# A change to a kernel

A Trainium2 kernel in Tile for eight cores. Each change is traced through the code before it is run; then its result is given, and at the end why.

## The inputs

From the reference program:

~~~python
D_MODEL = 1024
BATCH = 1
SEQ = 512
DEPTH = 1
CHUNK = 64
EPS = 1e-6
LRU_WIDTH = D_MODEL
LRU_HEADS = 8
LRU_HEAD_DIM = LRU_WIDTH // LRU_HEADS
LRU_CONV = 4
LRU_C = 8.0
CONV_WIDTH = D_MODEL
CONV_GROUPS = 8
CONV_K = 3
N_BRANCHES = 2
IN_COLS = 2 * LRU_WIDTH + 3 * CONV_WIDTH + N_BRANCHES * D_MODEL
PEER_HEADS = 8
PEER_NKEYS = 128
PEER_N = PEER_NKEYS * PEER_NKEYS
PEER_DKEY = 256
PEER_HALF = PEER_DKEY // 2
PEER_TOPK = 16
PEER_BLOCK = 128
kernel_name = "hybrid_rglru_shortconv_peer"
_drawn_inputs = setup_float32
def setup_float32(seed: int = 0) -> dict:
    key = jax.random.key(0)
    ks = jax.random.split(key, 20)
    f = jnp.float32
    L = DEPTH
    def nrm(k, shape, scale):
        return jax.random.normal(k, shape, f) * scale
    x = nrm(ks[0], (BATCH, SEQ, D_MODEL), 1.0)
    norm1_g = 1.0 + nrm(ks[1], (L, D_MODEL), 0.02)
    w_in = nrm(ks[2], (L, D_MODEL, IN_COLS), D_MODEL ** -0.5)
    conv_a_w = nrm(ks[3], (L, LRU_CONV, LRU_WIDTH), LRU_CONV ** -0.5)
    conv_a_b = nrm(ks[4], (L, LRU_WIDTH), 0.01)
    w_a = nrm(ks[5], (L, LRU_HEADS, LRU_HEAD_DIM, LRU_HEAD_DIM), LRU_HEAD_DIM ** -0.5)
    b_a = nrm(ks[6], (L, LRU_WIDTH), 0.01)
    w_x = nrm(ks[7], (L, LRU_HEADS, LRU_HEAD_DIM, LRU_HEAD_DIM), LRU_HEAD_DIM ** -0.5)
    b_x = nrm(ks[8], (L, LRU_WIDTH), 0.01)
    a_init = jax.random.uniform(ks[9], (L, LRU_WIDTH), f, 0.9, 0.999)
    sig = a_init ** (1.0 / LRU_C)
    lru_lambda = jnp.log(sig) - jnp.log1p(-sig)
    conv_b_w = nrm(ks[10], (L, CONV_K, CONV_WIDTH), CONV_K ** -0.5)
    w_out = nrm(ks[11], (L, D_MODEL, D_MODEL), D_MODEL ** -0.5)
    norm2_g = 1.0 + nrm(ks[12], (L, D_MODEL), 0.02)
    peer_wq = nrm(ks[13], (L, D_MODEL, PEER_HEADS * PEER_DKEY), D_MODEL ** -0.5)
    peer_subkeys = nrm(ks[14], (L, PEER_HEADS, 2, PEER_NKEYS, PEER_HALF), PEER_HALF ** -0.5)
    peer_u = nrm(ks[15], (L, PEER_N, D_MODEL), D_MODEL ** -0.5)
    peer_v = nrm(ks[16], (L, PEER_N, D_MODEL), PEER_HEADS ** -0.5)
    final_g = 1.0 + nrm(ks[17], (D_MODEL,), 0.02)
    return {"x": x, "norm1_g": norm1_g, "w_in": w_in, "conv_a_w": conv_a_w, "conv_a_b": conv_a_b,
            "w_a": w_a, "b_a": b_a, "w_x": w_x, "b_x": b_x, "lru_lambda": lru_lambda,
            "conv_b_w": conv_b_w, "w_out": w_out, "norm2_g": norm2_g, "peer_wq": peer_wq,
            "peer_subkeys": peer_subkeys, "peer_u": peer_u, "peer_v": peer_v, "final_g": final_g}
def setup_float32(seed=0):
    import zlib
    import numpy as np
    out = dict(_drawn_inputs(seed))
    spreads = {}
    factors = {'b_a': 51.297, 'b_x': 38.198, 'final_g': 8.238}
    for name, (base, spread) in spreads.items():
        noise = np.random.default_rng([zlib.crc32(name.encode()), seed]).standard_normal(out[name].shape)
        drawn = base * np.exp(spread * noise) if base else spread * noise
        out[name] = __import__('jax').numpy.asarray(drawn.astype(out[name].dtype))
    for name, factor in factors.items():
        out[name] = (out[name] * factor).astype(out[name].dtype)
    return out
def setup_inputs():
    return {k: jnp.asarray(v).astype(jnp.bfloat16) for k, v in setup_float32(0).items()}
~~~

## The kernel

This version passes the check below.

~~~python
from concourse import mybir
import concourse.bass as bass
from concourse.masks import make_identity
BF = mybir.dt.bfloat16
F32 = mybir.dt.float32
U32 = mybir.dt.uint32
A = mybir.AluOpType
AF = mybir.ActivationFunctionType
AX = mybir.AxisListType
GROUPS = [list(range(8))]
EPS = 1e-6
def input_shard_spec():
    a = ("core_a", "core_b", "hbm")
    return {
        "conv_a_w": (None, None, a),
        "conv_a_b": (None, a),
        "w_a": (None, a, None, None),
        "b_a": (None, a),
        "w_x": (None, a, None, None),
        "b_x": (None, a),
        "lru_lambda": (None, a),
        "conv_b_w": (None, None, a),
        "peer_wq": (None, None, a),
        "peer_subkeys": (None, a, None, None, None),
        "peer_u": (None, a, None),
        "peer_v": (None, a, None),
    }
def kernel(tc, ins, outs):
    nc = tc.nc
    pid = nc.sync.partition_id()
    out = outs[0][0]
    E = mybir.EngineType
    with tc.sbuf_pool(name="sb", bufs=1) as sb, tc.psum_pool(name="ps", bufs=1) as ps:
        mgr = [sb.tile([128, 8, 32], BF, name=f"mgr{h}") for h in range(2)]
        xall = [sb.tile([128, 8, 8, 32], BF, name=f"xall{h}") for h in range(2)]
        pk = [sb.tile([128, 96], BF, name=f"pk{h}") for h in range(2)]
        gt = [sb.tile([128, 8, 256], BF, name=f"gt{m}") for m in range(4)]
        orx = [sb.tile([128, 1024], BF, name=f"orx{m}") for m in range(3)]
        orl = [sb.tile([128, 512], BF, name=f"orl{d}") for d in range(2)]
        fin = [sb.tile([128, 1024], BF, name=f"fin{m}") for m in range(4)]
        shared = [t[:] for t in mgr + xall + pk + gt + orx + orl + fin]
        with tc.collective(replica_groups=GROUPS, shared_outs=shared, sems=19) as cc:
            sems = list(cc.sems)
            def send(dst, src, **how):
                sem = sems.pop(0)
                inc = cc.remote_dma_broadcast_einops(dst, src, remote_sem=sem, **how)
                cc.wait_inc(sem, inc, acquire=[dst])
            K = dict(tc=tc, nc=nc, ins=ins, out=out, sb=sb, ps=ps, pid=pid, send=send, mgr=mgr,
                     xall=xall, pk=pk, gt=gt, orx=orx, orl=orl, fin=fin)
            with tc.manual_schedule(engines={E.PE, E.DVE, E.Activation, E.SP, E.Pool}):
                with tc.sbuf_pool(name="arena", bufs=1) as arena:
                    body(arena=arena, **K)
def rstd(nc, sb, nhalf, ms, p, name):
    r = sb.tile([128, 1], F32, name=name)
    nc.gpsimd.tensor_tensor(out=r[0:p], in0=ms, in1=nhalf[0:p, 0:1], op=A.pow)
    return r
class At:
    def __init__(self, arena, offset):
        self.arena, self.offset = arena, offset
    def tile(self, shape, dtype, name, bufs=1):
        n = {BF: 2, F32: 4, U32: 4}[dtype]
        for s in shape[1:]:
            n *= s
        n = (n + 31) // 32 * 32
        if not hasattr(self, "seen"):
            self.seen = {}
        if name not in self.seen:
            self.seen[name] = self.offset
            self.offset += n * bufs
        return self.arena.tile(shape, dtype, name=name, bufs=bufs, offset=self.seen[name])
def body(*, tc, nc, ins, out, sb, arena, ps, pid, send, mgr, xall, pk, gt, orx, orl, fin):
    V, S, T, P = nc.vector, nc.scalar, nc.tensor, nc.gpsimd
    ld = nc.sync.dma_start
    a_x, a_w, a_v, ea = At(arena, 0), At(arena, 16384), At(arena, 30720), At(arena, 63488)
    def mm_tile(name="mm", bufs=4):
        return ps.tile([128, 512], F32, name=name, bufs=bufs)
    def tp_tile():
        return ps.tile([128, 8, 128], BF, name="tp", bufs=2)
    lam = ea.tile([1, 128], BF, name="lam")
    nc.scalar.dma_start(out=lam[:], in_=ins["lru_lambda"][:, :])
    g1r = ea.tile([1, 1024], BF, name="g1r")
    nc.scalar.dma_start(out=g1r[:], in_=ins["norm1_g"][0:1, :])
    x = a_x.tile([128, 4, 1024], BF, name="x")
    xsrc = ins["x"][0].rearrange("(m p) d -> m p d", p=128)
    win = a_w.tile([128, 8, 7, 128], BF, name="win")
    wsrc = ins["w_in"][0].rearrange("(k p) (s c) -> s p k c", p=128, s=7)
    def ld_x(m):
        ld(out=x[:, m], in_=xsrc[m])
    def ld_w(s):
        ld(out=win[:, :, s], in_=wsrc[s][:, :, bass.ds(pid * 128, 128)])
    ld_x(0)
    ld_x(1)
    ld_w(0)
    ld_w(1)
    wa = ea.tile([128, 2, 128], BF, name="wa")
    ld(out=wa[:, 0], in_=ins["w_a"][0, 0])
    ld(out=wa[:, 1], in_=ins["w_x"][0, 0])
    ld_w(4)
    ld_x(2)
    ld_w(2)
    ld_x(3)
    for s in (3, 5, 6):
        ld_w(s)
    xo = ea.tile([64, 1024], BF, name="xo")
    for m in range(4):
        ld(out=xo[m * 16 : m * 16 + 16], in_=ins["x"][0][bass.ds(pid * 16 + m * 128, 16), :])
    wout = a_v.tile([128, 8, 1024], BF, name="wout")
    wo_src = ins["w_out"][0].rearrange("(k p) d -> p k d", p=128)
    for q in range(4):
        ld(out=wout[:, 2 * q : 2 * q + 2], in_=wo_src[:, 2 * q : 2 * q + 2])
    usrc = ins["peer_u"][0].rearrange("(e j) d -> j e d", j=128)
    ur = {}
    def ld_u(e):
        ur[e] = a_v.tile([128, 2, 1024], BF, name="ur", bufs=4)
        ld(out=ur[e][:], in_=usrc[:, 2 * e : 2 * e + 2])
    wq = sb.tile([128, 8, 256], BF, name="wq")
    sk = ea.tile([128, 2, 128], BF, name="sk")
    seen = sb.tile([1, 8], BF, name="seen")
    def hold(ap):
        ld(out=seen[:], in_=ap)
    rows = ea.tile([18, 128], BF, name="rows")
    ident = sb.tile([128, 128], BF, name="ident")
    make_identity(nc, ident[:])
    nhalf = sb.tile([128, 1], F32, name="nhalf")
    P.memset(nhalf[:], -0.5)
    P.dma_start(out=rows[0:4], in_=ins["conv_a_w"][0])
    P.dma_start(out=rows[4:5], in_=ins["conv_a_b"][:, :])
    P.dma_start(out=rows[5:6], in_=ins["b_a"][:, :])
    P.dma_start(out=rows[6:7], in_=ins["b_x"][:, :])
    P.dma_start(out=rows[7:10], in_=ins["conv_b_w"][0])
    P.dma_start(out=rows[10:18], in_=ins["norm2_g"][0].rearrange("(k p) -> k p", p=128))
    onesb = sb.tile([128, 128], BF, name="onesb")
    V.memset(onesb[:], 1.0)
    onesf = sb.tile([32, 128], F32, name="onesf")
    V.memset(onesf[:], 1.0)
    xap = ea.tile([128, 515], BF, name="xap")
    V.memset(xap[:, 0:3], 0.0)
    cvp = ea.tile([128, 514], BF, name="cvp")
    V.memset(cvp[:, 0:2], 0.0)
    lt = mm_tile()
    T.matmul(lt[:, 0:1], lhsT=lam[:], rhs=onesb[0:1, 0:1], start=True, stop=True)
    sp = ea.tile([128, 1], F32, name="sp")
    S.activation(sp[:], lt[:, 0:1], AF.Softplus, scale=-1.0)
    c4 = ea.tile([128, 1], F32, name="c4")
    V.tensor_scalar(out=c4[:], in0=sp[:], scalar1=-4.0, scalar2=None, op0=A.mult)
    g1 = ea.tile([128, 1024], BF, name="g1")
    for d in range(2):
        gp = mm_tile()
        T.matmul(gp[:], lhsT=onesb[0:1, :], rhs=g1r[:, d * 512 : d * 512 + 512], start=True,
                 stop=True)
        V.tensor_copy(g1[:, d * 512 : d * 512 + 512], gp[:])
    wt = mm_tile("va", 2)
    for _ in range(24):
        T.matmul(wt[:, 0:128], lhsT=onesb[:], rhs=onesb[:], start=True, stop=True)
    warm = ea.tile([128, 1], F32, name="warm")
    S.activation(warm[:], sp[:], AF.Exp, scale=-1.0)
    ss = ea.tile([128, 4], F32, name="ss")
    mse = ea.tile([128, 4], F32, name="mse")
    xT = a_x.tile([128, 8, 512], BF, name="xT")
    junk = ea.tile([128, 1024], BF, name="junk")
    xn, r1 = {}, {}
    def squares(m):
        S.activation(junk[:], x[:, m], AF.Square, accum_out=ss[:, m : m + 1])
        P.tensor_scalar(out=mse[:, m : m + 1], in0=ss[:, m : m + 1], scalar1=1.0 / 1024,
                        scalar2=EPS, op0=A.mult, op1=A.add)
        r1[m] = rstd(nc, ea, nhalf, mse[:, m : m + 1], 128, f"r1{m}")
    def scale(m):
        xn[m] = ea.tile([128, 1024], BF, name="xn", bufs=2)
        for d in (0, 512):
            V.scalar_tensor_tensor(out=xn[m][:, d : d + 512], in0=x[:, m, d : d + 512],
                                   scalar=r1[m][:], in1=g1[:, d : d + 512], op0=A.mult,
                                   op1=A.mult)
    flipped = {}
    def flip(m, eng):
        flipped[m] = []
        for d in (0, 4):
            tp = tp_tile()
            for k in range(4):
                T.transpose(tp[:, k], xn[m][:, (d + k) * 128 : (d + k) * 128 + 128], ident[:])
            flipped[m].append((tp, d))
        if eng is not None:
            flip_out(m, eng)
    def flip_out(m, eng):
        for tp, d in flipped[m]:
            dst = xT[:, d : d + 4, m * 128 : m * 128 + 128]
            (V.tensor_copy if eng is V else S.copy)(dst, tp[:, 0:4])
    def proj(s, h, acc):
        for k in range(8):
            T.matmul(acc, lhsT=win[:, k, s], rhs=xT[:, k, h * 256 : h * 256 + 256], start=k == 0,
                     stop=k == 7)
    def f32t(name):
        return ea.tile([128, 256], F32, name=name, bufs=1)
    def bft(name):
        return ea.tile([128, 256], BF, name=name, bufs=1)
    vec = sb.tile([128, 18], F32, name="vec")
    hb = ea.tile([128, 2], F32, name="hb")
    dg = ea.tile([128, 7, 128], BF, name="dg")
    def vectors():
        vt = tp_tile()
        T.transpose(vt[:, 0, 0:18], rows[:], ident[0:18, 0:18])
        V.tensor_copy(vec[:], vt[:, 0, 0:18])
        for q, col in enumerate((0, 1, 2, 3, 7, 8, 9)):
            V.tensor_scalar(out=dg[:, q], in0=ident[:], scalar1=vec[:, col : col + 1],
                            scalar2=None, op0=A.mult)
        V.tensor_scalar(out=hb[:], in0=vec[:, 5:7], scalar1=0.5, scalar2=None, op0=A.mult)
    hh = ea.tile([128, 512], F32, name="hh")
    W = [dict() for _ in range(2)]
    def lru_conv(h):
        w, c = W[h], h * 256
        acc = mm_tile()
        for q in range(4):
            T.matmul(acc[:, 0:256], lhsT=dg[:, q], rhs=xap[:, c + q : c + q + 256], start=q == 0,
                     stop=q == 3)
        w["xc"] = bft(f"xc{h}")
        S.activation(w["xc"][:], acc[:, 0:256], AF.Identity, bias=vec[:, 4:5])
    def lru_gates(h):
        lru_gates_mm(h)
        lru_gates_dve(h)
    def lru_gates_mm(h):
        w = W[h]
        acc = mm_tile()
        for q in range(2):
            T.matmul(acc[:, q * 256 : q * 256 + 256], lhsT=wa[:, q], rhs=w["xc"][:], start=True,
                     stop=True)
        w["tr"], w["ti"] = f32t(f"tr{h}"), f32t(f"ti{h}")
        S.activation(w["tr"][:], acc[:, 0:256], AF.Tanh, scale=0.5, bias=hb[:, 0:1])
        w["tl"], w["al"] = f32t(f"tl{h}"), f32t(f"al{h}")
        S.activation(w["tl"][:], w["tr"][:], AF.Tanh, scale=c4[:], bias=c4[:])
        S.activation(w["al"][:], w["tr"][:], AF.Exp, scale=c4[:], bias=c4[:])
        S.activation(w["ti"][:], acc[:, 256:512], AF.Tanh, scale=0.5, bias=hb[:, 1:2])
    def lru_gates_dve(h):
        w = W[h]
        w["a2"] = f32t(f"a2{h}")
        V.tensor_tensor(out=w["a2"][:], in0=w["al"][:], in1=w["al"][:], op=A.mult)
        V.scalar_tensor_tensor(out=w["a2"][:], in0=w["a2"][:], scalar=1.0, in1=w["tl"][:],
                               op0=A.add, op1=A.mult)
        w["ix"] = f32t(f"ix{h}")
        V.scalar_tensor_tensor(out=w["ix"][:], in0=w["ti"][:], scalar=1.0, in1=w["xc"][:],
                               op0=A.add, op1=A.mult)
    def lru_root(h):
        w = W[h]
        w["sq"] = f32t(f"sq{h}")
        S.activation(w["sq"][:], w["a2"][:], AF.Sqrt, scale=-1.0)
    def lru_scan(h):
        w, c = W[h], h * 256
        V.scalar_tensor_tensor(out=w["ix"][:], in0=w["sq"][:], scalar=0.25, in1=w["ix"][:],
                               op0=A.mult, op1=A.mult)
        V.tensor_tensor_scan(hh[:, c : c + 256], w["al"][:], w["ix"][:],
                             0.0 if h == 0 else hh[:, c - 1 : c], A.mult, A.add)
    pga = ps.tile([128, 512], F32, name="va", bufs=2)
    def gate_in(h):
        w, c = W[h], h * 256
        proj(1, h, pga[:, c : c + 256])
    def gate_poly(h):
        w, c = W[h], h * 256
        w["g3"], w["th"], w["ga"] = f32t(f"g3{h}"), f32t(f"th{h}"), f32t(f"ga{h}")
        V.tensor_copy(w["ga"][:], pga[:, c : c + 256])
        V.tensor_tensor(out=w["g3"][:], in0=w["ga"][:], in1=w["ga"][:], op=A.mult)
        V.tensor_scalar(out=w["g3"][:], in0=w["g3"][:], scalar1=0.044715, scalar2=1.0, op0=A.mult,
                        op1=A.add)
        V.tensor_tensor(out=w["g3"][:], in0=w["g3"][:], in1=w["ga"][:], op=A.mult)
    def gate_tanh(h):
        w = W[h]
        S.activation(w["th"][:], w["g3"][:], AF.Tanh, scale=0.7978845608028654)
    def gate_out(h):
        w = W[h]
        V.scalar_tensor_tensor(out=w["g3"][:], in0=w["th"][:], scalar=1.0, in1=w["ga"][:],
                               op0=A.add, op1=A.mult)
    def xa_in(h):
        acc = mm_tile()
        proj(0, h, acc[:, 0:256])
        S.copy(xap[:, 3 + h * 256 : 259 + h * 256], acc[:, 0:256])
    def cv_in(h):
        w, c = W[h], h * 256
        acc = mm_tile()
        proj(4, h, acc[:, 0:256])
        w["cb"] = bft(f"cb{h}")
        S.copy(w["cb"][:], acc[:, 0:256])
        acc = mm_tile()
        proj(2, h, acc[:, 0:256])
        V.tensor_tensor(out=cvp[:, 2 + c : 258 + c], in0=acc[:, 0:256], in1=w["cb"][:], op=A.mult)
    def cv_conv(h):
        w, c = W[h], h * 256
        w["py"] = mm_tile("va", 2) if h == 0 else mm_tile()
        for q in range(3):
            T.matmul(w["py"][:, 0:256], lhsT=dg[:, 4 + q], rhs=cvp[:, c + q : c + q + 256],
                     start=q == 0, stop=q == 2)
    def cv_out(h):
        w = W[h]
        acc = mm_tile()
        proj(3, h, acc[:, 0:256])
        w["bb"] = bft(f"bb{h}")
        S.copy(w["bb"][:], acc[:, 0:256])
        w["yb"] = f32t(f"yb{h}")
    def cv_mul(h):
        w = W[h]
        V.tensor_tensor(out=w["yb"][:], in0=w["py"][:, 0:256], in1=w["bb"][:], op=A.mult)
    def sig(h, s):
        w = W[h]
        acc = mm_tile()
        proj(s, h, acc[:, 0:256])
        w[s] = f32t(f"sg{s}{h}")
        S.activation(w[s][:], acc[:, 0:256], AF.Tanh, scale=0.5)
    def merge_a(h):
        w = W[h]
        V.scalar_tensor_tensor(out=w["g3"][:], in0=w[5][:], scalar=1.0, in1=w["g3"][:], op0=A.add,
                               op1=A.mult)
    def merge(h):
        w, c = W[h], h * 256
        V.scalar_tensor_tensor(out=w["yb"][:], in0=w[6][:], scalar=1.0, in1=w["yb"][:], op0=A.add,
                               op1=A.mult)
        V.tensor_tensor(out=w["g3"][:], in0=w["g3"][:], in1=hh[:, c : c + 256], op=A.mult)
        mg = ea.tile([128, 8, 32], BF, name="mg", bufs=2)
        V.tensor_tensor(out=mg[:].rearrange("p s (m i) -> p m s i", m=2),
                        in0=w["g3"][:].rearrange("p (m s i) -> p m s i", m=2, s=8),
                        in1=w["yb"][:].rearrange("p (m s i) -> p m s i", m=2, s=8), op=A.add)
        send(mgr[h][:], mg[:], rearrange="R p S f -> S p R f")
        hold(mg[0:1, 0, 0:8])
    uT = sb.tile([128, 8, 16, 128], BF, name="uT")
    def uflip(e, eng):
        tp = tp_tile()
        for k in range(8):
            T.transpose(tp[:, k], ur[e // 2][:, e % 2, k * 128 : k * 128 + 128], ident[:])
        (V.tensor_copy if eng is V else S.copy)(uT[:, :, e], tp[:])
    skT = sb.tile([128, 2, 128], BF, name="skT")
    def kflip():
        tp = tp_tile()
        for hf in range(2):
            T.transpose(tp[:, hf], sk[:, hf], ident[:])
        V.tensor_copy(skT[:], tp[:, 0:2])
    xoT = ea.tile([128, 8, 64], BF, name="xoT")
    def oflip():
        tp = tp_tile()
        for k in range(8):
            T.transpose(tp[:, k, 0:64], xo[:, k * 128 : k * 128 + 128], ident[0:64, 0:64])
        S.copy(xoT[:], tp[:, :, 0:64])
    hh2 = [sb.tile([128, 8, 32], BF, name=f"hh2{h}") for h in range(2)]
    g2b = vec[:, 10:18].unsqueeze(2).broadcast_to([128, 8, 32])
    def wo_mm(h):
        w = W[h]
        acc = mm_tile()
        w["wo"] = acc[:, 0:256].rearrange("p (k t) -> p k t", t=32)
        for k in range(8):
            for r in range(8):
                T.matmul(w["wo"][:, k], lhsT=wout[:, r, k * 128 : k * 128 + 128],
                         rhs=mgr[h][:, r], start=r == 0, stop=r == 7)
    a_ns = At(arena, 0), At(arena, 16384)
    def norm2(h):
        w = W[h]
        hT = a_ns[h].tile([128, 8, 32], F32, name=f"hT{h}")
        V.scalar_tensor_tensor(out=hT[:], in0=w["wo"], scalar=0.5,
                               in1=xoT[:, :, h * 32 : h * 32 + 32], op0=A.mult, op1=A.add)
        hsq = a_ns[h].tile([128, 8, 32], BF, name=f"hsq{h}")
        V.tensor_tensor(out=hsq[:], in0=hT[:], in1=hT[:], op=A.mult)
        hg = a_ns[h].tile([128, 8, 32], F32, name=f"hg{h}")
        V.tensor_tensor(out=hg[:], in0=hT[:], in1=g2b, op=A.mult)
        w["hT"], w["hsq"], w["hg"] = hT, hsq, hg
    def norm2_sum(h):
        w = W[h]
        hT, hsq = w["hT"], w["hsq"]
        sm = mm_tile()
        for k in range(8):
            T.matmul(sm[0:32, 0:1], lhsT=hsq[:, k], rhs=onesb[:, 0:1], start=k == 0, stop=k == 7)
        ms2 = a_ns[h].tile([32, 1], F32, name=f"ms2{h}")
        V.tensor_scalar(out=ms2[:], in0=sm[0:32, 0:1], scalar1=1.0 / 1024, scalar2=EPS,
                        op0=A.mult, op1=A.add)
        r2 = rstd(nc, ea, nhalf, ms2[:], 32, f"r2{h}")
        dr = a_ns[h].tile([32, 32], F32, name=f"dr{h}")
        V.tensor_scalar(out=dr[:], in0=ident[0:32, 0:32], scalar1=r2[0:32], scalar2=None,
                        op0=A.mult)
        w["dr"] = dr
    def norm2_out(h):
        w = W[h]
        hT, hg, dr = w["hT"], w["hg"], w["dr"]
        bc = mm_tile()
        T.matmul(bc[:, 0:32], lhsT=onesf[:], rhs=dr[:], start=True, stop=True)
        xs = a_ns[h].tile([128, 8, 32], BF, name=f"xs{h}")
        V.tensor_tensor(out=xs[:], in0=hg[:],
                        in1=bc[:, 0:32].unsqueeze(1).broadcast_to([128, 8, 32]), op=A.mult)
        send(xall[h][:].rearrange("p r k f -> p r (k f)"), xs[:].rearrange("p k f -> p (k f)"),
             repeat="R p f -> S p R f")
        hold(xs[0:1, 0, 0:8])
        V.tensor_copy(hh2[h][:], hT[:])
    qT = [sb.tile([128, 2, 2, 128], BF, name=f"qT{h}") for h in range(2)]
    def query(h):
        acc = mm_tile()
        for hf in range(2):
            o = acc[:, hf * 256 : hf * 256 + 256]
            for k in range(8):
                T.matmul(o, lhsT=wq[:, k, hf * 128 : hf * 128 + 128], rhs=xall[h][:, :, k, :],
                         start=k == 0, stop=k == 7)
        for hf in range(2):
            o = acc[:, hf * 256 : hf * 256 + 256]
            S.copy(qT[h][:, hf].rearrange("p m (r i) -> p m r i", i=16),
                   o.rearrange("p (r m i) -> p m r i", r=8, m=2))
    def scores(h):
        sc = mm_tile()[:].rearrange("p (m f n) -> p m f n", m=2, f=2)
        for m in range(2):
            for hf in range(2):
                T.matmul(sc[:, m, hf], lhsT=qT[h][:, hf, m], rhs=skT[:, hf], start=True, stop=True)
        return sc
    a_k = At(arena, 16384)
    def best16(rows):
        for s, t, x, rest in rows:
            V.max(t[:, 0:8], s)
        for s, t, x, rest in rows:
            V.match_replace(rest[:], t[:, 0:8], s, -3.0e38)
        for s, t, x, rest in rows:
            V.max_index(x[:, 0:8], t[:, 0:8], s)
        for s, t, x, rest in rows:
            V.max(t[:, 8:16], rest[:])
        for s, t, x, rest in rows:
            V.max_index(x[:, 8:16], t[:, 8:16], rest[:])
    def topk(h, sc):
        top = sb.tile([128, 2, 2, 16], F32, name="top", bufs=2)
        idx = sb.tile([128, 2, 2, 16], U32, name="idx", bufs=2)
        rows = [(sc[:, m, f], top[:, m, f], idx[:, m, f],
                 a_k.tile([128, 128], F32, name=f"rest{m}{f}")) for m in range(2)
                for f in range(2)]
        best16(rows)
        idf = sb.tile([128, 2, 2, 16], F32, name="idf", bufs=1)
        V.tensor_scalar(out=idf[:, :, 0], in0=idx[:, :, 0], scalar1=128.0, scalar2=None, op0=A.mult)
        V.tensor_copy(idf[:, :, 1], idx[:, :, 1])
        cand = sb.tile([128, 2, 64], F32, name="cand", bufs=1)
        code = sb.tile([128, 2, 64], F32, name="code", bufs=1)
        for dst, src in ((cand, top), (code, idf)):
            for lo, a0, na, nb in ((0, 0, 1, 16), (16, 1, 3, 8), (40, 4, 4, 4), (56, 8, 8, 1)):
                sh = [128, 2, na, nb]
                V.tensor_tensor(
                    out=dst[:, :, lo : lo + na * nb].rearrange("p m (a b) -> p m a b", b=nb),
                    in0=src[:, :, 0, a0 : a0 + na].unsqueeze(3).broadcast_to(sh),
                    in1=src[:, :, 1, 0:nb].unsqueeze(2).broadcast_to(sh), op=A.add)
        best = sb.tile([128, 2, 16], F32, name="best", bufs=1)
        pos = sb.tile([128, 2, 16], U32, name="pos", bufs=1)
        best16([(cand[:, m], best[:, m], pos[:, m],
                 a_k.tile([128, 64], F32, name=f"left{m}")) for m in range(2)])
        sh = [128, 2, 16]
        dl = sb.tile(sh, F32, name="dl", bufs=1)
        V.tensor_tensor(out=dl[:], in0=best[:], in1=best[:, :, 0:1].broadcast_to(sh),
                        op=A.subtract)
        th = sb.tile(sh, F32, name="th", bufs=1)
        return dict(dl=dl, th=th, pos=pos, code=code)
    def topk_exp(w):
        S.activation(w["th"][:], w["dl"][:], AF.Tanh, scale=0.5)
    def topk_codes(w):
        sh, pos, code, th = [128, 2, 16], w["pos"], w["code"], w["th"]
        posf = sb.tile(sh, F32, name="posf", bufs=1)
        V.tensor_copy(posf[:], pos[:])
        pc = sb.tile(sh, F32, name="pc", bufs=1)
        hit = a_k.tile([128, 2, 64], F32, name="hit", bufs=1)
        for k in range(16):
            for m in range(2):
                V.scalar_tensor_tensor(out=hit[:, m], in0=iot[:, 0:64, 0],
                                       scalar=posf[:, m, k : k + 1], in1=code[:, m],
                                       op0=A.is_equal, op1=A.mult,
                                       accum_out=pc[:, m, k : k + 1])
        pci = sb.tile([128, 2, 2, 16], U32, name="pci", bufs=1)
        ijg = sb.tile([128, 2, 3, 16], BF, name="ijg", bufs=2)
        V.tensor_copy(pci[:, 0], pc[:])
        V.tensor_scalar(out=pci[:, 1], in0=pci[:, 0], scalar1=127, scalar2=None,
                        op0=A.bitwise_and)
        V.tensor_scalar(out=pci[:, 0], in0=pci[:, 0], scalar1=7, scalar2=None,
                        op0=A.logical_shift_right)
        V.tensor_copy(ijg[:, :, 0:2].rearrange("p m c k -> p c m k"), pci[:])
        den = sb.tile(sh, F32, name="den", bufs=1)
        V.tensor_scalar(out=den[:], in0=th[:], scalar1=-1.0, scalar2=1.0, op0=A.mult, op1=A.add)
        rden = sb.tile(sh, F32, name="rden", bufs=1)
        V.reciprocal(rden[:], den[:])
        ex = sb.tile(sh, F32, name="ex", bufs=1)
        V.scalar_tensor_tensor(out=ex[:], in0=th[:], scalar=1.0, in1=rden[:], op0=A.add,
                               op1=A.mult)
        zz = sb.tile([128, 2], F32, name="zz", bufs=1)
        V.tensor_reduce(out=zz[:], in_=ex[:], axis=AX.X, op=A.add)
        rz = sb.tile([128, 2], F32, name="rz", bufs=1)
        V.reciprocal(rz[:], zz[:])
        V.tensor_tensor(out=ijg[:, :, 2], in0=ex[:], in1=rz[:].unsqueeze(2).broadcast_to(sh),
                        op=A.mult)
        return ijg
    def picks(h, ijg):
        tq = tp_tile()
        for m in range(2):
            for c in range(3):
                T.transpose(tq[0:16, m * 3 + c], ijg[:, m, c], ident[:])
        psd = sb.tile([16, 8, 6, 16], BF, name="psd", bufs=2)
        S.copy(psd[:].rearrange("p s c i -> p c s i"),
               tq[0:16, 0:6].rearrange("p c (s i) -> p c s i", i=16))
        send(pk[h][:], psd[:].rearrange("p s c i -> p s (c i)"),
             rearrange="R k S f -> S (R k) f")
    la = At(arena, 63488)
    onehot = {}
    def gates(m):
        ijg = pk[m // 2][:].rearrange("p (m c i) -> p m c i", m=2, c=3)[:, m % 2]
        bc = lambda c: ijg[:, c].unsqueeze(1).broadcast_to([128, 128, 16])
        oa = la.tile([128, 128, 16], BF, name="oa", bufs=2)
        ob = la.tile([128, 128, 16], BF, name="ob", bufs=2)
        V.tensor_tensor(out=ob[:], in0=iot[:], in1=bc(1), op=A.is_equal)
        V.tensor_tensor(out=oa[:], in0=iot[:], in1=bc(0), op=A.is_equal)
        (P if m % 2 else V).tensor_tensor(out=oa[:], in0=oa[:], in1=bc(2), op=A.mult)
        onehot[m] = oa, ob
    def gmat(m):
        oa, ob = onehot[m]
        gs = la.tile([128, 8, 16, 16], BF, name="gs", bufs=2)
        for q in range(4):
            gp = mm_tile()[:].rearrange("p (t i) -> p t i", t=4)
            for t in range(4):
                T.matmul(gp[:, t], lhsT=ob[:, :, 4 * q + t], rhs=oa[:, :, 4 * q + t],
                         start=True, stop=True)
            S.copy(gs[:, :, :, 4 * q : 4 * q + 4].rearrange("p s i t -> p t (s i)"), gp)
        send(gt[m][:], gs[:].rearrange("p s i t -> p s (i t)"), rearrange="R p S f -> S p R f")
    act = At(arena, 0).tile([128, 2, 16, 256], BF, name="act")
    def ublock(h, e):
        acc = mm_tile()
        for q in range(2):
            for k in range(8):
                T.matmul(acc[:, q * 256 : q * 256 + 256], lhsT=uT[:, k, e + q],
                         rhs=xall[h][:, :, k, :], start=k == 0, stop=k == 7)
        S.activation(act[:, h, e : e + 2].rearrange("p e t -> p (e t)"), acc[:],
                     AF.Gelu_apprx_tanh)
    hps = {}
    def gated(m):
        hp = la.tile([128, 16, 128], BF, name="hp", bufs=2)
        V.tensor_tensor(
            out=hp[:].rearrange("p e (r i) -> p e r i", i=16),
            in0=act[:, m // 2].rearrange("p e (r m i) -> p e r m i", r=8, m=2)[:, :, :, m % 2],
            in1=gt[m][:].rearrange("p r (e i) -> p e r i", i=16), op=A.mult)
        hps[m] = hp
    def vblock(m, inside):
        hp = hps[m]
        os = la.tile([128, 1024], BF, name="os", bufs=2)
        acc = [mm_tile("va", 2) for _ in range(2)]
        for e in range(16):
            for d in range(2):
                T.matmul(acc[d][:], lhsT=hp[:, e], rhs=v[:, e, d * 512 : d * 512 + 512],
                         start=e == 0, stop=e == 15)
            if e == 8:
                inside()
        S.copy(os[:, 0:512], acc[0][:])
        V.tensor_copy(os[:, 512:1024], acc[1][:])
        send(orx[m][:], os[:], rearrange="R (S i) f -> S (R i) f")
    def vblock_last(m, inside):
        hp = hps[m]
        os = la.tile([128, 1024], BF, name="os", bufs=2)
        for d in range(2):
            acc = mm_tile("va", 2)
            c = d * 512
            for e in range(16):
                T.matmul(acc[:], lhsT=hp[:, e], rhs=v[:, e, c : c + 512], start=e == 0,
                         stop=e == 15)
                inside(d, e)
            if d == 0:
                S.copy(os[:, 0:512], acc[:])
            else:
                S.copy(os[:, 512:768], acc[:, 0:256])
                V.tensor_copy(os[:, 768:1024], acc[:, 256:512])
            send(orl[d][:], os[:, c : c + 512], rearrange="R (S i) f -> S (R i) f")
    ys = {}
    a_y = At(arena, 16384)
    def resid(m):
        ys[m] = [mm_tile() for _ in range(2)]
        c = m % 2 * 16
        for k in range(8):
            o = ys[m][k // 4][0:16, k % 4 * 128 : k % 4 * 128 + 128]
            T.matmul(o, lhsT=hh2[m // 2][:, k, c : c + 16], rhs=ident[:], start=k % 4 == 0,
                     stop=False, skip_group_check=True)
    fin_t = {}
    def fin_sum(m, d):
        if d == 0:
            fin_t[m] = (a_y.tile([16, 1024], BF, name="yo", bufs=2),
                        a_y.tile([16, 1024], F32, name="yg", bufs=2),
                        la.tile([16, 3], F32, name="s3", bufs=2),
                        a_y.tile([16, 512], BF, name="yj", bufs=2))
        yo, yg, s3, yj = fin_t[m]
        y, c = ys[m][d], d * 512
        src = orl[d][:] if m == 3 else orx[m][:, c : c + 512]
        T.matmul(y[0:16], lhsT=sel[:], rhs=src, start=False, stop=True, skip_group_check=True)
        S.activation(yj[:], y[0:16], AF.Square, scale=1.0 / 32, accum_out=s3[:, d : d + 1])
        V.tensor_tensor(out=yg[:, c : c + 512], in0=y[0:16], in1=gf[:, c : c + 512], op=A.mult)
    def fin_out(m):
        yo, yg, s3, yj = fin_t[m]
        V.tensor_scalar(out=s3[:, 2:3], in0=s3[:, 0:1], scalar1=s3[:, 1:2], scalar2=EPS,
                        op0=A.add, op1=A.add)
        r3 = rstd(nc, la, nhalf, s3[:, 2:3], 16, f"r3{m}")
        S.activation(yo[:, 0:384], yg[:, 0:384], AF.Copy, scale=r3[0:16])
        V.tensor_scalar(out=yo[:, 384:1024], in0=yg[:, 384:1024], scalar1=r3[0:16], scalar2=None,
                        op0=A.mult)
        send(fin[m][:], yo[:], repeat="R i f -> S (R i) f")
        ld(out=out[m * 128 : m * 128 + 128, :], in_=fin[m][:])
    def finish(m):
        resid(m)
        fin_sum(m, 0)
        fin_sum(m, 1)
        fin_out(m)
    squares(0)
    squares(1)
    scale(0)
    flip(0, S)
    scale(1)
    flip(1, S)
    vectors()
    xa_in(0)
    gate_in(0)
    squares(2)
    gate_poly(0)
    lru_conv(0)
    scale(2)
    cv_in(0)
    squares(3)
    scale(3)
    lru_gates(0)
    iot = sb.tile([128, 128, 16], BF, name="iot")
    P.iota(iot[:], [[1, 128], [0, 16]], base=0, channel_multiplier=0,
           allow_small_or_imprecise_dtypes=True)
    flip(2, V)
    gate_tanh(0)
    lru_root(0)
    cv_out(0)
    cv_conv(0)
    sig(0, 5)
    flip(3, None)
    lru_scan(0)
    flip_out(3, V)
    gate_out(0)
    merge_a(0)
    sig(0, 6)
    cv_mul(0)
    merge(0)
    ld_u(0)
    ld_u(1)
    ld(out=wq[:], in_=ins["peer_wq"][0].rearrange("(k p) c -> p k c", p=128))
    ld(out=sk[:], in_=ins["peer_subkeys"][0, 0].rearrange("h n k -> n h k"))
    xa_in(1)
    gate_in(1)
    gate_poly(1)
    oflip()
    lru_conv(1)
    cv_in(1)
    wo_mm(0)
    norm2(0)
    lru_gates_mm(1)
    norm2_sum(0)
    cv_conv(1)
    norm2_out(0)
    lru_gates_dve(1)
    gate_tanh(1)
    lru_root(1)
    cv_out(1)
    ld_u(2)
    sig(1, 5)
    sig(1, 6)
    lru_scan(1)
    gate_out(1)
    merge_a(1)
    cv_mul(1)
    merge(1)
    ld_u(3)
    uflip(0, S)
    uflip(1, V)
    kflip()
    uflip(2, S)
    sel = sb.tile([128, 16], BF, name="sel")
    with nc.allow_low_precision(reason="0/1 sums are exact"):
        V.tensor_reduce(out=sel[:], in_=ident[:].rearrange("p (r i) -> p i r", i=16),
                        axis=AX.X, op=A.add)
    query(0)
    uflip(3, V)
    wo_mm(1)
    norm2(1)
    sc0 = scores(0)
    ublock(0, 0)
    norm2_sum(1)
    uflip(4, S)
    norm2_out(1)
    uflip(5, S)
    ld_u(4)
    ld_u(5)
    w0 = topk(0, sc0)
    for p in range(8):
        if p < 2:
            ld_u(6 + p)
        if p:
            ublock(0, 2 * p)
        for e in (2 * p + 6, 2 * p + 7):
            if e < 16:
                uflip(e, S)
        if p == 3:
            topk_exp(w0)
            ijg0 = topk_codes(w0)
            query(1)
        if p == 4:
            sc1 = scores(1)
            w1 = topk(1, sc1)
        if p == 5:
            picks(0, ijg0)
        if p == 7:
            topk_exp(w1)
            ijg1 = topk_codes(w1)
    hold(xall[1][0:1, 0, 0, 0:8])
    v = At(arena, 30720).tile([128, 16, 1024], BF, name="v")
    vsrc = ins["peer_v"][0].rearrange("(e j) d -> j e d", j=128)
    for e in range(8):
        ld(out=v[:, 2 * e : 2 * e + 2], in_=vsrc[:, 2 * e : 2 * e + 2])
    gf = la.tile([16, 1024], BF, name="gf")
    ld(out=gf[:], in_=ins["final_g"][:].rearrange("(o d) -> o d", o=1).broadcast_to([16, 1024]))
    gates(0)
    gates(1)
    for p in range(8):
        ublock(1, 2 * p)
        if p == 1:
            picks(1, ijg1)
        if p == 3:
            gmat(0)
        if p == 5:
            gmat(1)
    gates(2)
    gated(0)
    gmat(2)
    gates(3)
    vblock(0, lambda: None)
    gated(1)
    gmat(3)
    vblock(1, lambda: finish(0))
    gated(2)
    vblock(2, lambda: finish(1))
    gated(3)
    def under(d, e):
        if (d, e) == (0, 12):
            finish(2)
        if (d, e) == (1, 2):
            resid(3)
        if (d, e) == (1, 12):
            fin_sum(3, 0)
    vblock_last(3, under)
    fin_sum(3, 1)
    fin_out(3)
~~~

## The check

Each version is built for the chip and then run in the instruction-level simulator with its race detector on. The run must end, and the outputs must be finite and agree with the reference within bounds. A version can fail by a data race, a semaphore race, a deadlock, NaN or inf, wrong values, a read of memory that it has not written, or a refusal by the build. The simulator fills memory that was never written with NaN and refuses most reads of bytes that still belong to an earlier tile. Tile gives a tile its slot at its first write; tiles of one tag take their slots in the order in which the code first writes them, while other ready work may be reordered; a deadlock over slots is found when the kernel is built.

## Change 1, to the kernel above

~~~diff
--- before.py
+++ after.py
@@ -344,7 +344,7 @@
             for r in range(8):
                 T.matmul(w["wo"][:, k], lhsT=wout[:, r, k * 128 : k * 128 + 128],
                          rhs=mgr[h][:, r], start=r == 0, stop=r == 7)
-    a_ns = At(arena, 0), At(arena, 16384)
+    a_ns = At(arena, 0), At(arena, 8192)
     def norm2(h):
         w = W[h]
         hT = a_ns[h].tile([128, 8, 32], F32, name=f"hT{h}")
@@ -418,6 +418,8 @@
                  a_k.tile([128, 128], F32, name=f"rest{m}{f}")) for m in range(2)
                 for f in range(2)]
         best16(rows)
+        return top, idx
+    def topk_pairs(top, idx):
         idf = sb.tile([128, 2, 2, 16], F32, name="idf", bufs=1)
         V.tensor_scalar(out=idf[:, :, 0], in0=idx[:, :, 0], scalar1=128.0, scalar2=None, op0=A.mult)
         V.tensor_copy(idf[:, :, 1], idx[:, :, 1])
@@ -433,7 +435,7 @@
         best = sb.tile([128, 2, 16], F32, name="best", bufs=1)
         pos = sb.tile([128, 2, 16], U32, name="pos", bufs=1)
         best16([(cand[:, m], best[:, m], pos[:, m],
-                 a_k.tile([128, 64], F32, name=f"left{m}")) for m in range(2)])
+                 a_k.tile([128, 128], F32, name=f"rest{m}0")[:, 0:64]) for m in range(2)])
         sh = [128, 2, 16]
         dl = sb.tile(sh, F32, name="dl", bufs=1)
         V.tensor_tensor(out=dl[:], in0=best[:], in1=best[:, :, 0:1].broadcast_to(sh),
@@ -444,16 +446,21 @@
         S.activation(w["th"][:], w["dl"][:], AF.Tanh, scale=0.5)
     def topk_codes(w):
         sh, pos, code, th = [128, 2, 16], w["pos"], w["code"], w["th"]
-        posf = sb.tile(sh, F32, name="posf", bufs=1)
-        V.tensor_copy(posf[:], pos[:])
+        posb = sb.tile(sh, BF, name="posb", bufs=1)
+        V.tensor_copy(posb[:], pos[:])
+        eq = a_k.tile([128, 2, 64, 16], BF, name="eq")
+        prd = a_k.tile([128, 2, 64, 16], F32, name="prd")
         pc = sb.tile(sh, F32, name="pc", bufs=1)
-        hit = a_k.tile([128, 2, 64], F32, name="hit", bufs=1)
-        for k in range(16):
-            for m in range(2):
-                V.scalar_tensor_tensor(out=hit[:, m], in0=iot[:, 0:64, 0],
-                                       scalar=posf[:, m, k : k + 1], in1=code[:, m],
-                                       op0=A.is_equal, op1=A.mult,
-                                       accum_out=pc[:, m, k : k + 1])
+        for m in (1, 0):
+            V.tensor_tensor(out=eq[:, m], in0=iot[:, 0:64],
+                            in1=posb[:, m].unsqueeze(1).broadcast_to([128, 64, 16]),
+                            op=A.is_equal)
+            (P if m else V).tensor_tensor(
+                out=prd[:, m], in0=eq[:, m],
+                in1=code[:, m].unsqueeze(2).broadcast_to([128, 64, 16]), op=A.mult)
+        for m in range(2):
+            V.tensor_reduce(out=pc[:, m], in_=prd[:, m].rearrange("p c k -> p k c"), axis=AX.X,
+                            op=A.add)
         pci = sb.tile([128, 2, 2, 16], U32, name="pci", bufs=1)
         ijg = sb.tile([128, 2, 3, 16], BF, name="ijg", bufs=2)
         V.tensor_copy(pci[:, 0], pc[:])
@@ -484,6 +491,8 @@
         psd = sb.tile([16, 8, 6, 16], BF, name="psd", bufs=2)
         S.copy(psd[:].rearrange("p s c i -> p c s i"),
                tq[0:16, 0:6].rearrange("p c (s i) -> p c s i", i=16))
+        if h == 0:
+            hold(psd[0:1, 0, 0, 0:8])
         send(pk[h][:], psd[:].rearrange("p s c i -> p s (c i)"),
              rearrange="R k S f -> S (R k) f")
     la = At(arena, 63488)
@@ -507,21 +516,21 @@
                          start=True, stop=True)
             S.copy(gs[:, :, :, 4 * q : 4 * q + 4].rearrange("p s i t -> p t (s i)"), gp)
         send(gt[m][:], gs[:].rearrange("p s i t -> p s (i t)"), rearrange="R p S f -> S p R f")
-    act = At(arena, 0).tile([128, 2, 16, 256], BF, name="act")
+    act = [At(arena, 8192 * h).tile([128, 16, 256], BF, name=f"act{h}") for h in range(2)]
     def ublock(h, e):
         acc = mm_tile()
         for q in range(2):
             for k in range(8):
                 T.matmul(acc[:, q * 256 : q * 256 + 256], lhsT=uT[:, k, e + q],
                          rhs=xall[h][:, :, k, :], start=k == 0, stop=k == 7)
-        S.activation(act[:, h, e : e + 2].rearrange("p e t -> p (e t)"), acc[:],
+        S.activation(act[h][:, e : e + 2].rearrange("p e t -> p (e t)"), acc[:],
                      AF.Gelu_apprx_tanh)
     hps = {}
     def gated(m):
-        hp = la.tile([128, 16, 128], BF, name="hp", bufs=2)
+        hp = la.tile([128, 16, 128], BF, name="hp", bufs=3)
         V.tensor_tensor(
             out=hp[:].rearrange("p e (r i) -> p e r i", i=16),
-            in0=act[:, m // 2].rearrange("p e (r m i) -> p e r m i", r=8, m=2)[:, :, :, m % 2],
+            in0=act[m // 2][:].rearrange("p e (r m i) -> p e r m i", r=8, m=2)[:, :, :, m % 2],
             in1=gt[m][:].rearrange("p r (e i) -> p e r i", i=16), op=A.mult)
         hps[m] = hp
     def vblock(m, inside):
@@ -530,7 +539,7 @@
         acc = [mm_tile("va", 2) for _ in range(2)]
         for e in range(16):
             for d in range(2):
-                T.matmul(acc[d][:], lhsT=hp[:, e], rhs=v[:, e, d * 512 : d * 512 + 512],
+                T.matmul(acc[d][:], lhsT=hp[:, e], rhs=v[e // 8][:, e % 8, d * 512 : d * 512 + 512],
                          start=e == 0, stop=e == 15)
             if e == 8:
                 inside()
@@ -544,7 +553,7 @@
             acc = mm_tile("va", 2)
             c = d * 512
             for e in range(16):
-                T.matmul(acc[:], lhsT=hp[:, e], rhs=v[:, e, c : c + 512], start=e == 0,
+                T.matmul(acc[:], lhsT=hp[:, e], rhs=v[e // 8][:, e % 8, c : c + 512], start=e == 0,
                          stop=e == 15)
                 inside(d, e)
             if d == 0:
@@ -574,12 +583,18 @@
         src = orl[d][:] if m == 3 else orx[m][:, c : c + 512]
         T.matmul(y[0:16], lhsT=sel[:], rhs=src, start=False, stop=True, skip_group_check=True)
         S.activation(yj[:], y[0:16], AF.Square, scale=1.0 / 32, accum_out=s3[:, d : d + 1])
-        V.tensor_tensor(out=yg[:, c : c + 512], in0=y[0:16], in1=gf[:, c : c + 512], op=A.mult)
+        if d == 0:
+            fin_gain(m, 0)
+    def fin_gain(m, d):
+        yg, c = fin_t[m][1], d * 512
+        V.tensor_tensor(out=yg[:, c : c + 512], in0=ys[m][d][0:16], in1=gf[:, c : c + 512],
+                        op=A.mult)
     def fin_out(m):
         yo, yg, s3, yj = fin_t[m]
         V.tensor_scalar(out=s3[:, 2:3], in0=s3[:, 0:1], scalar1=s3[:, 1:2], scalar2=EPS,
                         op0=A.add, op1=A.add)
         r3 = rstd(nc, la, nhalf, s3[:, 2:3], 16, f"r3{m}")
+        fin_gain(m, 1)
         S.activation(yo[:, 0:384], yg[:, 0:384], AF.Copy, scale=r3[0:16])
         V.tensor_scalar(out=yo[:, 384:1024], in0=yg[:, 384:1024], scalar1=r3[0:16], scalar2=None,
                         op0=A.mult)
@@ -606,11 +621,12 @@
     cv_in(0)
     squares(3)
     scale(3)
-    lru_gates(0)
+    lru_gates_mm(0)
     iot = sb.tile([128, 128, 16], BF, name="iot")
     P.iota(iot[:], [[1, 128], [0, 16]], base=0, channel_multiplier=0,
            allow_small_or_imprecise_dtypes=True)
     flip(2, V)
+    lru_gates_dve(0)
     gate_tanh(0)
     lru_root(0)
     cv_out(0)
@@ -631,19 +647,19 @@
     xa_in(1)
     gate_in(1)
     gate_poly(1)
-    oflip()
     lru_conv(1)
     cv_in(1)
+    oflip()
     wo_mm(0)
     norm2(0)
     lru_gates_mm(1)
     norm2_sum(0)
     cv_conv(1)
+    gate_tanh(1)
+    cv_out(1)
     norm2_out(0)
     lru_gates_dve(1)
-    gate_tanh(1)
     lru_root(1)
-    cv_out(1)
     ld_u(2)
     sig(1, 5)
     sig(1, 6)
@@ -654,81 +670,87 @@
     merge(1)
     ld_u(3)
     uflip(0, S)
+    query(0)
     uflip(1, V)
     kflip()
-    uflip(2, S)
     sel = sb.tile([128, 16], BF, name="sel")
     with nc.allow_low_precision(reason="0/1 sums are exact"):
         V.tensor_reduce(out=sel[:], in_=ident[:].rearrange("p (r i) -> p i r", i=16),
                         axis=AX.X, op=A.add)
-    query(0)
-    uflip(3, V)
-    wo_mm(1)
-    norm2(1)
     sc0 = scores(0)
     ublock(0, 0)
+    t0 = topk(0, sc0)
+    wo_mm(1)
+    uflip(2, S)
+    uflip(3, S)
+    norm2(1)
+    ublock(0, 2)
+    w0 = topk_pairs(*t0)
     norm2_sum(1)
     uflip(4, S)
-    norm2_out(1)
     uflip(5, S)
     ld_u(4)
+    norm2_out(1)
     ld_u(5)
-    w0 = topk(0, sc0)
-    for p in range(8):
-        if p < 2:
-            ld_u(6 + p)
-        if p:
-            ublock(0, 2 * p)
-        for e in (2 * p + 6, 2 * p + 7):
+    v = [At(arena, 30720 + 16384 * n).tile([128, 8, 1024], BF, name=f"v{n}") for n in range(2)]
+    vsrc = ins["peer_v"][0].rearrange("(e j) d -> j e d", j=128)
+    def ld_v(e):
+        ld(out=v[e // 8][:, e % 8 : e % 8 + 2], in_=vsrc[:, e : e + 2])
+    for p in range(2, 8):
+        if p < 4:
+            ld_u(4 + p)
+        if p == 4:
+            topk_exp(w0)
+            ijg0 = topk_codes(w0)
+            hold(xall[1][0:1, 0, 0, 0:8])
+            for e in range(0, 8, 2):
+                ld_v(e)
+        ublock(0, 2 * p)
+        for e in (2 * p + 2, 2 * p + 3):
             if e < 16:
                 uflip(e, S)
-        if p == 3:
-            topk_exp(w0)
-            ijg0 = topk_codes(w0)
+        if p == 5:
             query(1)
-        if p == 4:
+        if p == 6:
             sc1 = scores(1)
-            w1 = topk(1, sc1)
-        if p == 5:
+            t1 = topk(1, sc1)
             picks(0, ijg0)
         if p == 7:
+            w1 = topk_pairs(*t1)
+    for e in range(8, 16, 2):
+        ld_v(e)
+    gf = la.tile([16, 1024], BF, name="gf")
+    ld(out=gf[:], in_=ins["final_g"][:].rearrange("(o d) -> o d", o=1).broadcast_to([16, 1024]))
+    for p in range(8):
+        ublock(1, 2 * p)
+        if p == 0:
             topk_exp(w1)
             ijg1 = topk_codes(w1)
-    hold(xall[1][0:1, 0, 0, 0:8])
-    v = At(arena, 30720).tile([128, 16, 1024], BF, name="v")
-    vsrc = ins["peer_v"][0].rearrange("(e j) d -> j e d", j=128)
-    for e in range(8):
-        ld(out=v[:, 2 * e : 2 * e + 2], in_=vsrc[:, 2 * e : 2 * e + 2])
-    gf = la.tile([16, 1024], BF, name="gf")
-    ld(out=gf[:], in_=ins["final_g"][:].rearrange("(o d) -> o d", o=1).broadcast_to([16, 1024]))
-    gates(0)
-    gates(1)
-    for p in range(8):
-        ublock(1, 2 * p)
-        if p == 1:
+            gates(0)
+            gates(1)
+        if p == 2:
             picks(1, ijg1)
-        if p == 3:
+        if p == 4:
             gmat(0)
-        if p == 5:
+        if p == 6:
             gmat(1)
     gates(2)
     gated(0)
     gmat(2)
     gates(3)
+    gated(1)
     vblock(0, lambda: None)
-    gated(1)
     gmat(3)
+    gated(2)
     vblock(1, lambda: finish(0))
-    gated(2)
+    gated(3)
     vblock(2, lambda: finish(1))
-    gated(3)
     def under(d, e):
-        if (d, e) == (0, 12):
+        if (d, e) == (0, 10):
             finish(2)
         if (d, e) == (1, 2):
             resid(3)
-        if (d, e) == (1, 12):
-            fin_sum(3, 0)
     vblock_last(3, under)
+    fin_sum(3, 0)
     fin_sum(3, 1)
     fin_out(3)
~~~

### Trace

1. The hunks in order.
- `a_ns` for h=1 moves from arena byte 16384 to 8192.
- `topk` splits into `topk` and `topk_pairs`. The `left{m}` tiles become slices of new `rest{m}0` tiles.
- `topk_codes` replaces 32 fused compares with `eq` (bf16), `prd` (fp32) and a reduce. Half m=1 of `prd` is made on GpSimd.
- `picks(0)` gains `hold(psd[0:1, 0, 0, 0:8])`.
- `act` becomes two tiles at 0 and 8192, `hp` gets three buffers, and `v` is two tiles at 30720 and 47104.
- `fin_gain` is split out of `fin_sum`; the second half runs in `fin_out`.
- The schedule moves `lru_gates_dve(0)`, `oflip`, `gate_tanh(1)`, `cv_out(1)`, `query(0)`, `norm2(1)`, the top-k parts, the `v` loads, `gates`, `gated` and the tail.

2. Arena map, low part. `x` is 4·1024·2 = 8192 B at 0; `xT` is 8·512·2 = 8192 B, ending at 16384. `win` is 8·7·128·2 = 14336 B, ending at 30720. `wout` is 16384 B, ending at 47104, and four `ur` buffers of 4096 B end at 63488. One `a_ns` set is 1024+512+1024+32+128+512 = 3232 B, so h=0 lies over `x` and h=1 over `xT`. Does any `proj` still read `xT` when `hT1` is written? The last reader is `sig(1, 6)`, and `norm2(1)` comes after `merge(1)`. Closed.

3. Does `act0` destroy live `norm2(0)` data? `ublock(0, 0)` is traced after `norm2_out(0)`, whose last reads are the xs send, `hold(xs[0:1, 0, 0:8])` and `V.tensor_copy(hh2[h][:], hT[:])`. The write has to wait for those releases, and none of them needs it. `act0` ends at 8192, where `hT1` begins, so `ublock(0, 0)` and `ublock(0, 2)` may now precede `norm2_out(1)`. `act1` is first written by `ublock(1, 0)`, after `norm2_out(1)`. Closed.

4. Space at 16384. Four `rest` tiles take 2048 B, to 18432; `eq` takes 2·64·16·2 = 4096, to 22528; `prd` takes 2·64·16·4 = 8192, to 30720. That meets `v0` without overlapping it. Later `a_y` uses 4096+8192+2048 = 14336 B, also to 30720, and its first write is in `finish(0)`, after both `topk_codes`. `win` is dead after `sig(1, 6)`.

5. `rest{m}0` in `topk_pairs` is a new tile of the same name and offset with one buffer. The old `rest00` is last read by `V.max_index(x[:, 8:16], t[:, 8:16], rest[:])` in `topk`, before the new write. The slice is [128,64], matching `cand[:, m]`. `rest[:]` on a slice is ordinary indexing. Closed.

6. Values of the new code lookup. `posb` holds 0..63, exact in bf16. `iot[:, 0:64]` is [128,64,16] and holds c at index c. `eq[c,k]` is 1 only at c = pos[k]. `prd` multiplies by `code`, at most 127·128+127 = 16383, into fp32, where it is exact. The reduce over c adds one nonzero and 63 zeros into fp32 `pc`, so low precision does not arise. All 16 columns and both m are written: m=1 first through GpSimd, m=0 through VectorE. Every operand of the GpSimd instruction is in SBUF, so the Trainium skill's rule that GpSimd cannot touch PSUM is kept. The VectorE inputs all start at partition 0, so the different-quadrant hazard is absent. The reduce waits for GpSimd through the tile dependency on `prd`.

7. Single-buffer tiles across the two halves. `dl`, `th`, `pos` and `code` of h=0 are last read in `topk_codes(w0)` at p=4. `topk_pairs(*t1)` rewrites them at p=7. `top` and `idx` have two buffers. `ijg0` is read by `picks(0)` at p=6. No write waits on a later reader.

8. The `ur` ring and `uT`. Before the loop `ld_u(4)` needs `uflip` 0 and 1, and `ld_u(5)` needs 2 and 3; both pairs are earlier. At p=2 `ld_u(6)` needs 4 and 5, done. At p=3 `ld_u(7)` needs 6 and 7, flipped at p=2. The last flips, 14 and 15, fall at p=6. `ublock(0, 2p)` at p=2 reads slices 4 and 5 (flipped earlier), at p=4 reads 8 and 9 (flipped at p=3), at p=7 reads 14 and 15. Each is written first.

9. The `v` loads. `ld_v(0..6)` fills `v0` over `wout`; its last reader `wo_mm(1)` is long before p=4. `ld_v(8..14)` fills `v1` over `ur` after the loop, behind `uflip(15)`. Indices: e=14 gives `v[1][:, 6:8]` from `vsrc[:, 14:16]`; the matmuls use `v[e // 8][:, e % 8]`, so all 16 blocks match.

10. Can SP block for ever? `hold(xall[1]...)` at p=4 waits for every core's `norm2_out(1)`. That send needs `wo_mm(1)`, `mgr[1]` and `xoT`, none of which comes from a later SP load. `ld_u(7)` is already ahead of the hold. The new psd hold waits on a ScalarE copy that needs `ijg0`, with nothing behind it on SP. The copy fills all of `psd`, so the eight elements are written.

11. PSUM. `tp` 2, `mm` 4 and `va` 2 make eight banks, unchanged. Near cv_conv(1), `py` stays live while F (`cv_out`), `bc` and the two `sig` tiles pass. These are freed by ScalarE or VectorE work that does not need `sig(1, 6)` to precede `cv_mul(1)`. `sc0` is read in `topk(0)`, before `norm2(1)` on VectorE. In the tail, `resid` takes two `mm` tiles and `fin_out` frees the second; `finish(2)` completes before `resid(3)`. `vblock_last` uses only `va`.

12. `fin_gain(m, 1)` reads `ys[m][1]` in `fin_out`, after the stop matmul and before both `yo` writes read `yg`. It takes one PSUM input and one SBUF input. Its read and ScalarE's Square read the same bank. The Trainium skill warns that two readers also collide, but Tile orders same-bank accesses by two engines. Closed.

13. Upper region. `la` is 2048+8192+8192+8192+12288+4096+64+128 = 43200 B, ending at 106688. `ea` sums to about 51904 B, ending near 115392, so the third `hp` does not raise the arena. Its `ea` tiles are dead by `gates(0)`: `xoT`, `mg` and r2 are last used around `norm2(1)` and `merge(1)`.

14. `hp` trips: `gated(0)`, `(1)`, `(2)` take three slots; `gated(3)` needs `hp` 0, freed by `vblock(0)`. `gated(2)` needs `gt[2]` from `gmat(2)`, and `gated(3)` needs `gmat(3)`, both earlier on PE. `oa`/`ob` with two buffers: `gates(2)` follows `gmat(0)` and `gates(3)` follows `gmat(1)`.

15. Sends remain 2+2+2+4+3+2+4 = 19 for 19 semaphores, in the same order on all cores. `lru_gates_dve` precedes `lru_root` in both halves, and `gate_tanh(1)` follows `gate_poly(1)`.

16. Forecast: no fault was found. The riskiest new access is `prd` ending exactly at `v0`'s first byte while `ld_v` runs; the sum in step 4 (30720) closes it. What remains is a builder rule on the mixed-dtype GpSimd multiply. A pass is expected.

Verdict before the run: it passes the check (chance of passing: 87 in 100).

### Result

The version passed the check.

## Why change 1 passed

A near version deadlocked:

~~~text
concourse.bass_interp.DeadlockException: Deadlock detected!
Tile left0_906 (needed by I-910, InstMatchReplace from kernel.py::407) is waiting for a slot of tag 'offset=18432 bytes=256 bufs=1 align_bytes=32' of pool 'arena' (bufs=1); live tiles on the bytes of that tag's free slots: hg1_871.
If tiles on the same bytes must be live at the same time, give one of them other bytes, for example with offset= or a larger ring window.
Core 0, ins I-911, InstMatchReplace from kernel.py::407 deadlocked waiting for instruction I-910, InstMatchReplace from kernel.py::407 to start in instruction I-911
[cut]
~~~

From that version to this one:

~~~diff
--- before.py
+++ after.py
@@ -345,5 +345,5 @@
                 T.matmul(w["wo"][:, k], lhsT=wout[:, r, k * 128 : k * 128 + 128],
                          rhs=mgr[h][:, r], start=r == 0, stop=r == 7)
-    a_ns = At(arena, 0), At(arena, 16384)
+    a_ns = At(arena, 0), At(arena, 8192)
     def norm2(h):
         w = W[h]
@@ -436,5 +436,5 @@
         pos = sb.tile([128, 2, 16], U32, name="pos", bufs=1)
         best16([(cand[:, m], best[:, m], pos[:, m],
-                 a_k.tile([128, 64], F32, name=f"left{m}")) for m in range(2)])
+                 a_k.tile([128, 128], F32, name=f"rest{m}0")[:, 0:64]) for m in range(2)])
         sh = [128, 2, 16]
         dl = sb.tile(sh, F32, name="dl", bufs=1)
@@ -517,5 +517,5 @@
             S.copy(gs[:, :, :, 4 * q : 4 * q + 4].rearrange("p s i t -> p t (s i)"), gp)
         send(gt[m][:], gs[:].rearrange("p s i t -> p s (i t)"), rearrange="R p S f -> S p R f")
-    act = At(arena, 0).tile([128, 2, 16, 256], BF, name="act")
+    act = [At(arena, 8192 * h).tile([128, 16, 256], BF, name=f"act{h}") for h in range(2)]
     def ublock(h, e):
         acc = mm_tile()
@@ -524,5 +524,5 @@
                 T.matmul(acc[:, q * 256 : q * 256 + 256], lhsT=uT[:, k, e + q],
                          rhs=xall[h][:, :, k, :], start=k == 0, stop=k == 7)
-        S.activation(act[:, h, e : e + 2].rearrange("p e t -> p (e t)"), acc[:],
+        S.activation(act[h][:, e : e + 2].rearrange("p e t -> p (e t)"), acc[:],
                      AF.Gelu_apprx_tanh)
     hps = {}
@@ -531,5 +531,5 @@
         V.tensor_tensor(
             out=hp[:].rearrange("p e (r i) -> p e r i", i=16),
-            in0=act[:, m // 2].rearrange("p e (r m i) -> p e r m i", r=8, m=2)[:, :, :, m % 2],
+            in0=act[m // 2][:].rearrange("p e (r m i) -> p e r m i", r=8, m=2)[:, :, :, m % 2],
             in1=gt[m][:].rearrange("p r (e i) -> p e r i", i=16), op=A.mult)
         hps[m] = hp
~~~

The riskiest place is VectorE's order around `norm2(1)`. `topk_pairs(*t0)` stands after `norm2(1)`, which writes `hT1` and `hg1`, and before `norm2_out(1)`, which reads them last on the same engine. With `At(arena, 16384)`, `hg1` covers bytes 17920 to 18944 and `left0` starts at 18432. `left0` therefore waits for `hg1`, while the read that frees `hg1` queues behind it. The message shows the wait: `left0` waiting at offset 18432, live tile `hg1_871`. The code has one reader of `hg1`, the multiply into `xs` in `norm2_out(1)`; the message does not name it. The rule that a tile needs its bytes free at first write comes from the message.

`a_ns = At(arena, 0), At(arena, 8192)` ends the second set at 11424, clear of the top-k bytes. The reuse of `rest{m}0` alone would not suffice, since `rest00` overlaps `hT1` at 16384 (not run). It does end `prd` at 30720; with the `left` tiles, as in the near version, it ends at 31232, inside `v0`, an overlap that the message does not report. Splitting `act` leaves 8192 free while `ublock(0, 0)` already writes `act0`; one 16384-byte `act` would be live there (not run).

The kernel before the change traced `norm2_out(1)` before `topk(0, sc0)`.

The trace in hindsight. The forecast was right. Steps 2 to 4 decided it: the second norm set is placed at 8192 and the top-k scratch fills 16384 to 30720. The trace did not test `topk_pairs(*t0)` against `hT1` and `hg1` still live; step 2 asked only about `xT`, step 5 only about the old `rest00`, so the real risk is closed by offsets rather than by argument. Two steps are false in detail, though their conclusions hold. Step 7 has `dl` last read in `topk_codes(w0)` and `th` rewritten by `topk_pairs(*t1)`; `topk_exp(w0)` reads `dl` last, and `topk_exp(w1)` rewrites `th`. Step 10 says that nothing is behind the `psd` hold on SP; the loads of `v[1]` and `gf` and the output stores are, but the copy that the hold waits for needs none of them.

Recounted and correct: 3232, 30720, 43200, 51904, 19 sends. The pass settles step 16's doubt about the mixed-dtype GpSimd multiply at build and in the simulator. It settles nothing about a chip.

To carry over. When a manual schedule moves a block between a tile's write and its last read on the same engine, compare the bytes of every tile first written in that block with the tiles still live. Recount the end of the region when scratch tiles are added or reused.
